# A change to a kernel

A Trainium2 kernel in raw Bass. Each change is traced through the code before it is run; then its result is given, and at the end why.

## The inputs

From the reference program:

~~~python
D_MODEL = 1024
BATCH = 1
SEQ = 256
DEPTH = 1
GRID_W = 64
CTX_LEN = 256
RET_HEADS = 8
RET_QK_DIM = 128
RET_V_DIM = 256
RET_QK = RET_HEADS * RET_QK_DIM
RET_V = RET_HEADS * RET_V_DIM
RET_CHUNK = 128
ROPE_BASE = 10000.0
CONV_DIM = D_MODEL
CONV_WIDTH = 31
N_BRANCHES = 2
N_GROUPS = 4
EXPERTS_PER_GROUP = 8
N_EXPERTS = N_GROUPS * EXPERTS_PER_GROUP
EXPERT_TOP_K = 2
EXPERT_FF = 512
LN_EPS = 1e-5
ALPHA = (2.0 * DEPTH) ** 0.25
BETA = (8.0 * DEPTH) ** -0.25
Q_OFF = 0
K_OFF = Q_OFF + RET_QK
V_OFF = K_OFF + RET_QK
G_OFF = V_OFF + RET_V
GLU_OFF = G_OFF + RET_V
GATE_OFF = GLU_OFF + 2 * CONV_DIM
IN_COLS = GATE_OFF + N_BRANCHES * D_MODEL
EPS = 1e-6
CHUNK = 128
GM_GROUPS = 8
GM_GROUP_DIM = 64
GM_WIDTH = GM_GROUPS * GM_GROUP_DIM
WINDOW = 128
Q_HEADS = 8
KV_HEADS = 2
Q_PER_KV = Q_HEADS // KV_HEADS
HEAD_DIM = 64
ATTN_WIDTH = Q_HEADS * HEAD_DIM
KV_WIDTH = KV_HEADS * HEAD_DIM
REL_BUCKETS = 32
REL_MAX_EXACT = REL_BUCKETS // 2
REL_MAX_DIST = 128
TOP_K = 2
def setup_inputs(seed=0):
    out = dict(first_inputs(seed))
    for name, value in second_inputs(seed + 1).items():
        if name != "x":
            out[name + "_2"] = value
    return out
def setup_inputs(seed=0):
    import zlib
    import numpy as np
    out = dict(_drawn_inputs(seed))
    spreads = {}
    factors = {'b_ada': 6.688,
     'b_in': 5.553,
     'conv_dw_b': 8.0,
     'conv_ln_g': 26.888,
     'conv_ln_b': 50.034,
     'b_conv_out': 39.945,
     'b_mix_out': 13.141,
     'b_router_grp': 23.813,
     'b_router_exp': 27.188,
     'ln2_b': 2.965,
     'attn_norm_g_2': 3.647,
     'gm_v_norm_g_2': 31.41,
     'gm_b_spatial_2': 20.75,
     'attn_sinks_2': 34.176,
     'router_group_b_2': 26.672,
     'router_expert_b_2': 31.264,
     'ln1_b': 3.247,
     'ffn_norm_g_2': 8.0,
     'router_group_w_2': 3.119,
     'router_expert_w_2': 3.538,
     'expert_w_gate_2': 2.738}
    for name, (base, spread) in spreads.items():
        noise = np.random.default_rng([zlib.crc32(name.encode()), seed]).standard_normal(out[name].shape)
        drawn = base * np.exp(spread * noise) if base else spread * noise
        out[name] = __import__('jax').numpy.asarray(drawn.astype(out[name].dtype))
    for name, factor in factors.items():
        out[name] = (out[name] * factor).astype(out[name].dtype)
    return out
~~~

## The kernel

This version passes the check below. Parts that the changes do not touch are left out, as marked.

~~~python
from contextlib import ExitStack
import numpy as np
import concourse.bass as bass
from concourse import mybir
F32 = mybir.dt.float32
ALU = mybir.AluOpType
ACT = mybir.ActivationFunctionType
AX = mybir.AxisListType
P = 128
D = 1024
L = 256
DT = D // P
LT = L // P
HEADS, DV = 8, 256
TAPS = 31
HALO = TAPS // 2
RING = 3
BLK = 4096
LN_EPS, RMS_EPS = 1e-5, 1e-6
KSCALE = 128 ** -0.5
ALPHA = 2.0 ** 0.25
GROUPS = 4
EXPERTS = (32, 16)
MEAN = ("conv", "ln1", "ln2")
SLOTS = 64
QH, HD = 8, 64
MASKED = -1e30
def columns(*parts):
    at, out = 0, {}
    for name, n in parts:
        out[name] = at
        at += n
    return out, at
VCOLS, NV = columns(("b_ada", 48), ("b_q", 8), ("b_k", 8), ("b_za", 8), ("b_zb", 8), ("b_gates", 16),
                    ("conv_b", 8), ("conv_g", 8), ("conv_lb", 8), ("b_conv", 8), ("b_mix", 8), ("ln1_g", 8),
                    ("ln1_b", 8), ("ln2_g", 8), ("ln2_b", 8), ("attn_g", 8), ("ffn_g", 8), ("final_g", 8),
                    ("taps", 8 * TAPS))
RCOLS, NR = columns(("decay", 16), ("rb0", 36), ("rb1", 20), ("sinks", 8), ("gm_g", 512))
CCOLS, NC = columns(("ident", 128), ("ones", 128), ("rot", 128), ("pick", 2), ("cos", 256), ("sin", 256), ("dpos", 512),
                    ("dneg", 512), ("ln2", 512), ("nfb", 512), ("mctx", 4), ("causal", 128), ("tri", 128), ("pcol", 1),
                    ("slot", 65), ("eps", 2))
def make_jobs():
    jobs, srcs = [], []
    for src, n, kinds in (("ada", 4, ["ada"]), ("glu", 4, ["cm8"]), ("k", 2, ["cm8", "tm8c"]),
                          ("q", 2, ["cm8"]), ("v", 4, ["tm8", "tm8c"]), ("ada", 8, ["ada"]), ("g", 4, ["tm8"]), ("gates", 4, ["cm8"]),
                          ("ret", 4, ["cm16"]), ("cout", 2, ["cm8"]), ("mix", 2, ["cm8"]),
                          ("u2", 1, ["cm8"]), ("v2", 1, ["tm8"]), ("q2", 1, ["cm8"]), ("kv2", 1, ["kv"]),
                          ("gates2", 4, ["cm8"]), ("pa", 1, ["cm4", "cm4"]), ("pb", 1, ["cm4", "cm4"]),
                          ("out2", 2, ["cm8"])):
        first = sum(x[0] == src for x in srcs)
        for b in range(first, first + n):
            for half, kind in enumerate(kinds):
                i = len(jobs)
                jobs.append(dict(src=src, b=b, kind=kind, half=half, w=len(srcs), i=i, pair=i % 2, use=i // 2))
            srcs.append((src, b))
    last_of = {j["w"]: j["i"] for j in jobs}
    return jobs, {(j["src"], j["b"], j["half"]): j for j in jobs}, srcs, last_of
def build(nc, a, stop=99, dbg=None):
    jobs, J, srcs, last_of = make_jobs()
    moe_w = [srcs.index(("u2", 0)), len(srcs)]
    with ExitStack() as ctx:
        def sb(name, shape):
            return ctx.enter_context(nc.sbuf_tensor(name, shape, F32))
        def sem(name):
            return ctx.enter_context(nc.semaphore(name))
# ... lines 66 to 72 left out
        RA = sb("RA", [P, 2 * DT, L])
# ... lines 74 to 77 left out
        V = sb("V", [P, 2 * DT, L])
        biasr = sb("biasr", [P, 2, 512])
        zpad = sb("zpad", [P, DT, L + 2 * HALO])
        conv = sb("conv", [P, DT, L])
        raw = sb("raw", [P, 4, L])
        Eqd = sb("Eqd", [P, 4, L])
# ... lines 84 to 99 left out
        rt = biasr[:, :, :].rearrange("p a n -> p (a n)")
        def flat(t):
            return t[:, :, :].rearrange("p a n -> p (a n)")
        xg = flat(raw)[:, 0:512]
        xts = flat(qd)[:, 0:512].rearrange("p (c m) -> p c m", c=4)
        hid, sg = qd[:, 2, :], Eqd[:, 0, :]
        hts = qd[:, 3, :].rearrange("p (c m) -> p c m", c=2)
        mw = flat(V)
        ys, S = mw[:, 0:512], mw[:, 512:768]
        Sk = mw[:, 768:1280].rearrange("p (k n) -> p k n", k=2)
# ... lines 110 to 113 left out
        G = mw[:, 3584:3712].rearrange("p (t n) -> p t n", t=LT)
        slotno = mw[:, 3712:3777]
        lgT = mw[:, 3780:4036]
        hot, rel = flat(Vc)[0:32, 0:384], flat(Vc)[0:32, 512:512 + QH]
        outside, relb = flat(Vc)[0:QH, 1024:1408], flat(Vc)[0:QH, 1536:1920]
        pT = flat(zpad)
        gu, aT, bT = conv[:, 0:4, :], conv[:, 4:8, :], Eqd
        q2, k2, v2 = RA[:, 0:4, :], RA[:, 4, :], RA[:, 5, :]
        ws = flat(S0s).rearrange("p (g t) -> p g t", g=8)
        warm = table[:, P - 1:P]
        tab = table[:, :].bitcast(mybir.dt.int32)
        ctxT, ucT = RA[:, 0:DT], RA[:, DT:2 * DT]
        Kct = flat(Kc).rearrange("p (a n) -> p a n", a=LT)
        Vct = flat(Vc).rearrange("p (a n) -> p a n", a=LT)
        Vt = flat(V).rearrange("p (a n) -> p a n", a=LT)
        On = flat(RA).rearrange("p (a n) -> p a n", a=LT)
        adaR = flat(raw).rearrange("p (a n) -> p a n", a=2)
        retT, gT, mT, SQ = Vc, V, kT, qT
        raw2 = flat(raw).rearrange("p (a n) -> p a n", a=LT)
        PP = [ctx.enter_context(nc.psum_tensor(f"PP{i}", [P, 4, L], F32)) for i in range(2)]
        MB = [ctx.enter_context(nc.psum_tensor(f"MB{i}", [P, 2, L], F32)) for i in range(4)]
        bank = [flat(PP[i // 2])[:, 512 * (i % 2):512 * (i % 2 + 1)] for i in range(4)]
        PPt = [p[:, :, :].rearrange("p a n -> p (a n)").rearrange("p (a n) -> p a n", a=LT) for p in PP]
        relb_d = nc.dram_tensor("relb_d", [QH, P, 384], F32, kind="Internal")
        RT, _ = columns(("lt", 72), ("gd", 8), ("e2", 2), ("gm", 2), ("gw", 2), ("cm", 2), ("eq", 16), ("c", 16), ("hg", 8),
# ... lines 139 to 143 left out
        def r_(name):
            return rt[:, RT[name]:RT[name] + widths[name]]
        def cst(name, n):
            return const[:, CCOLS[name]:CCOLS[name] + n]
        def col(name, t):
            return vec[:, VCOLS[name] + t:VCOLS[name] + t + 1]
        def rowc(name, n):
            return row[:, RCOLS[name]:RCOLS[name] + n]
        ident, ones, rotm = cst("ident", P), cst("ones", P), cst("rot", P)
        lg = lgs[:, 5, :]
        ld_c, ld_first, ld_rest, ld_x, ld_ctx, ld_wr = (sem(n) for n in ("ld_c", "ld_first", "ld_rest", "ld_x", "ld_ctx", "ld_wr"))
# ... lines 155 to 168 left out
        LN = {k: sem(f"ln_{k}") for k in ("in", "mean", "centred", "squared", "summed", "rooted", "divided", "out_a", "out_v")}
        STEPS = {"in": 2, "mean": 1, "centred": 2, "squared": 2, "summed": 1, "rooted": 1, "divided": 2, "out_a": 1, "out_v": 1}
        LN_BASE, done = {}, dict.fromkeys(STEPS, 0)
        for name in ("conv", "ln1", "ln2", "attn", "ffn", "final"):
            LN_BASE[name] = dict(done)
            for k, steps in STEPS.items():
                if (k not in ("mean", "centred") or name in MEAN) and (k, name) != ("in", "attn"):
                    done[k] += steps
        def ln_wait(eng, name, step, value):
            eng.wait_ge(LN[step], LN_BASE[name][step] + value)
# ... lines 179 to 181 left out
        for n in range(2):
            moe.append({k: sem(f"{k}{n}") for k in (
                "logits", "logits_kept", "logits_turned", "gexp_in", "eexp_in", "gexp_out", "eexp_out", "hot_ready", "ranks", "items_in",
                "items_ps", "items_ready", "u_turned", "u_rows", "diag_ready", "bc_ps", "bc_kept", "wg_full", "wu_full",
                "wd_full", "g_ready", "gathered", "xg_kept", "xt_ps", "xts_ready", "gate_done", "up_done", "down_done",
                "sg_ready", "hid_ready", "ht_ps", "ht_ready", "y_kept", "s_ready", "scattered", "acc_done", "step")})
        b2 = {k: sem(f"b2_{k}") for k in ("ld", "relb_ps", "relb_sb", "relb_dram", "relb_full", "vvar",
# ... lines 189 to 191 left out
        def out_wait(eng, name):
            ln_wait(eng, name, "out_a", 1)
            ln_wait(eng, name, "out_v", 1)
        def half_in(eng, name, half):
            if name == "attn":
                ln_wait(eng, "ln2", ("out_a", "out_v")[half], 1)
            else:
                ln_wait(eng, name, "in", half + 1)
        def ln_say(eng, ins, name, step, value):
            ins.then_inc(LN[step], 1)
            ln_wait(eng, name, step, value)
        def w_wait(eng, w):
            eng.wait_ge(w_full[w % RING], 16 * (w // RING + 1))
        def job_wait(eng, j):
            eng.wait_ge(job_done, j["i"] + 1)
        class Own:
            def __init__(self, eng, sem_):
                self.eng, self.sem, self.n = eng, sem_, 0
            def link(self, ins):
                self.n += 1
                ins.then_inc(self.sem, 1)
                self.eng.wait_ge(self.sem, self.n)
        def say(eng, ins, sem_, value):
            ins.then_inc(sem_, 1)
            eng.wait_ge(sem_, value)
        block = ctx.enter_context(nc.Block())
        locals_for_dbg = {"uT": uT[:, :, :], "hT": hT[:, :, :], "kT": kT[:, :, :], "qT": qT[:, :, :], "Kc": Kc[:, :, :],
                          "conv": conv[:, :, :], "V": V[:, 0:8, :], "Vc": Vc[:, 0:8, :], "On": RA[:, 0:8, :], "RA1": RA[:, 8:16, :],
                          "z": zpad[:, :, 0:256], "gT": V[:, 8:16, :]}
        @block.sync
        def _(sp):
            def load(w):
                src, b = srcs[w]
                if w >= RING and not moe_w[0] <= w < moe_w[0] + RING:
                    sp.wait_ge(job_done, last_of[w - RING] + 1)
                s = a["w_" + src]
                sp.dma_start(ring[:, w % RING, 0:s.shape[2]], s[b]).then_inc(w_full[w % RING], 16)
            def experts(n):
# ... lines 230 to 235 left out
                T = sp.value_load(tab[0:1, 64:65], min_val=EXPERTS[n], max_val=EXPERTS[n] + 8)
# ... lines 237 to 258 left out
            else:
                for half, out in enumerate(("out_a", "out_v")):
                    ln_wait(sp, "final", out, 1)
                    sp.dma_start(a["out"][:, 4 * half:4 * half + 4], uT[:, 4 * half:4 * half + 4, :]).then_inc(out_done, 16)
                sp.wait_ge(out_done, 32)
        @block.gpsimd
        def _(pool):
# ... lines 266 to 275 left out
            if stop > 4:
                pool.wait_ge(moe[0]["logits"], 1)
                pool.dma_start(flat(S0s), a["ws"].rearrange("s g t -> s (g t)")).then_inc(b2["ld"], 16)
                for g in range(8):
                    pool.dma_start(flat(Ph)[64 * (g % 2):64 * (g % 2) + 64, (g // 2) * P:(g // 2 + 1) * P],
# ... lines 281 to 291 left out
        def _(act):
# ... lines 293 to 307 left out
            def modulate(r, tiles, src, dst):
                for t in tiles:
                    ins = nc.scalar.activation(dst[:, t, :], src[:, t, :], ACT.Identity, bias=modT[:, r, t:t + 1],
                                               scale=modT[:, r, 8 + t:9 + t])
                ins.then_inc(u_ready, 1)
# ... lines 313 to 328 left out
            def raw_copy(r, src, b, bias):
                j = J[src, b, 0]
                job_wait(act, j)
                if r:
                    act.wait_ge(rope_done, r)
                else:
                    act.wait_ge(pair_free[1], J["glu", 3, 0]["use"] + 1)
                for i in range(4):
                    ins = nc.scalar.activation(raw[:, i, :], PP[j["pair"]][:, i, :], ACT.Identity,
                                               bias=col(bias, 4 * b + i))
                ins.then_inc(pair_free[j["pair"]], 1)
# ... lines 340 to 342 left out
            def decays(h):
                act.wait_ge(dec_arg, h + 1)
                dd = Ddec[:, 2 * (h % 2):2 * (h % 2) + 2, :]
                nc.scalar.activation(dd, dd, ACT.Exp).then_inc(dec_ready, 1)
            def q_exps(h):
                if h >= 2:
                    act.wait_ge(q_decayed, h - 1)
                else:
                    act.wait_ge(rope_done, 4)
                for d in range(2):
                    ins = nc.scalar.activation(Eqd[:, 2 * (h % 2) + d, :], nfb[:, d * L:(d + 1) * L], ACT.Exp,
                                               scale=lg[:, 8 * d + h:8 * d + h + 1])
                ins.then_inc(eq_ready, 1)
            def s0_copy(h):
                act.wait_ge(s0_ps, h + 1)
                if h >= 2:
                    act.wait_ge(o_ps, h - 1)
                nc.scalar.activation(S0s[:, 2 * (h % 2):2 * (h % 2) + 2, :], MB[0][:, :, :], ACT.Copy).then_inc(s0_sb, 1)
            def o_copy(h):
                act.wait_ge(o_ps, h + 1)
                nc.scalar.activation(On[:, :, h * DV:(h + 1) * DV], MB[2 + h % 2][:, :, :], ACT.Copy).then_inc(o_kept, 1)
# ... lines 364 to 376 left out
            def turned_copy(b):
                act.wait_ge(ret_turned, b + 1)
                for q in range(2):
                    ins = nc.scalar.activation(retT[:, 4 * b + 2 * q:4 * b + 2 * q + 2, :], MB[2 * (b % 2) + q][:, :, :],
                                               ACT.Copy)
                ins.then_inc(ret_kept, 1)
# ... lines 383 to 396 left out
            def squares(name, src):
                eps = 0 if name in MEAN else 1
                for half in range(2):
                    if name in MEAN:
                        ln_wait(act, name, "centred", half + 1)
                    else:
                        half_in(act, name, half)
                    h = slice(4 * half, 4 * half + 4)
                    nc.scalar.activation(SQ[:, h, :], src[:, h, :], ACT.Square).then_inc(LN["squared"], 1)
                nc.scalar.activation(warm, cst("eps", 1), ACT.Sqrt)
                ln_wait(act, name, "summed", 1)
                nc.scalar.activation(rs[:, :], MB[1][:, 0, :], ACT.Sqrt, bias=cst("eps", 2)[:, eps:eps + 1]).then_inc(LN["rooted"], 1)
            def gains(name, dst, scale, bias):
                ln_wait(act, name, "divided", 1)
                for t in range(4):
                    ins = nc.scalar.activation(dst[:, t, :], dst[:, t, :], ACT.Identity, scale=scale(t), bias=bias(t))
                ln_say(act, ins, name, "out_a", 1)
            squares("conv", conv)
            for half, out in enumerate(("out_a", "out_v")):
                ln_wait(act, "conv", "divided", half + 1)
                for t in range(4 * half, 4 * half + 4):
                    ins = nc.scalar.activation(conv[:, t, :], conv[:, t, :], ACT.Silu, scale=col("conv_g", t), bias=col("conv_lb", t))
                ln_say(act, ins, "conv", out, 1)
            if stop > 2:
                squares("ln1", hT)
                ln_wait(act, "ln1", "divided", 1)
                for t in range(4):
                    ins = nc.scalar.activation(uT[:, t, :], hT[:, t, :], ACT.Identity, bias=fold[:, 1, t:t + 1],
                                               scale=fold[:, 0, t:t + 1])
                ins.then_inc(LN["out_a"], 1)
            def route_and_experts(n):
                m = moe[n]
                cols = GROUPS + EXPERTS[n]
                act.wait_ge(m["logits"], 1)
                act.wait_ge(m["y_kept"], 1)
                nc.scalar.activation(lgT[0:cols, :], MB[2][0:cols, 0, :], ACT.Copy).then_inc(m["logits_kept"], 1)
                for t in range(LT):
                    act.wait_ge(m["u_turned"], t + 1)
                    ins = nc.scalar.activation(Kct[:, t, :], flat(PP[t]), ACT.Copy)
                ins.then_inc(m["u_rows"], 1)
                act.wait_ge(m["gexp_in"], 1)
                nc.scalar.activation(r_("gd"), r_("gd"), ACT.Exp).then_inc(m["gexp_out"], 1)
                act.wait_ge(m["eexp_in"], 1)
                nc.scalar.activation(r_("e2"), r_("e2"), ACT.Exp).then_inc(m["eexp_out"], 1)
                def keep(done, value, out, src, ready, **kw):
                    act.wait_ge(m[done], value)
                    nc.scalar.activation(out, src, ACT.Copy, **kw).then_inc(m[ready], 1)
                def keep_rows(value):
                    keep("gathered", value, xg, bank[3], "xg_kept")
                def keep_turned(value):
                    keep("xt_ps", value, xts, bank[0].rearrange("p (c m) -> p c m", c=4), "xts_ready")
                keep_rows(1)
                act.wait_ge(m["bc_ps"], 1)
                nc.scalar.activation(placer, bank[1].rearrange("p (k n) -> p k n", k=2), ACT.Copy, scale=float(D))
                nc.scalar.activation(weightr, bank[2].rearrange("p (k n) -> p k n", k=2), ACT.Copy, scale=float(D)
                                     ).then_inc(m["bc_kept"], 1)
                keep_turned(1)
                act.wait_ge(m["items_ready"], 1)
                T = act.value_load(tab[0:1, 64:65], min_val=EXPERTS[n], max_val=EXPERTS[n] + 8)
                with act.Fori(0, T) as i:
                    act.wait_ge(m["gate_done"], i + 1)
                    act.wait_ge(m["hid_ready"], i + 1)
                    nc.scalar.activation(sg, bank[0][:, 0:L], ACT.Silu).then_inc(m["sg_ready"], 1)
                    keep_rows(i + 2)
                    keep_turned(i + 2)
                    keep("ht_ps", i + 1, hts, bank[1][:, L:2 * L].rearrange("p (c m) -> p c m", c=2), "ht_ready")
            if stop > 3:
                route_and_experts(0)
            if stop > 4:
                squares("ln2", hT)
                gains("ln2", hT, lambda t: col("ln2_g", t), lambda t: col("ln2_b", t))
                squares("attn", hT)
                gains("attn", uT, lambda t: col("attn_g", t), lambda t: 0.0)
                act.wait_ge(b2["relb_sb"], 1)
                act.dma_start(relb_d.ap(), relb[:, None, :].broadcast_to([QH, P, 384])).then_inc(b2["relb_dram"], 16)
                def copy_job(src, out, func, b=0, **kw):
                    j = J[src, b, 0]
                    job_wait(act, j)
                    say(act, nc.scalar.activation(out, PP[j["pair"]][:, :, :], func, **kw), pair_free[j["pair"]], j["use"] + 1)
# ... lines 476 to 485 left out
                for qb in range(2):
# ... lines 487 to 492 left out
                    for q in range(4 if qb else 2):
                        ins = nc.scalar.activation(pT[:, q * 512:(q + 1) * 512], flat(MB[q]), ACT.Copy)
                    ins.then_inc(b2["p_kept"], 1)
                    if not qb:
                        copy_job("gates2", gT[:, 8:12, :], ACT.Sigmoid, 2)
                squares("ffn", hT)
                gains("ffn", uT, lambda t: col("ffn_g", t), lambda t: 0.0)
            if stop > 5:
                route_and_experts(1)
                squares("final", hT)
                gains("final", uT, lambda t: col("final_g", t), lambda t: 0.0)
            if dbg is not None:
                act.sem_inc(dbg_fin, 1)
        @block.tensor
        def _(pe):
            def job(j):
                w_wait(pe, j["w"])
                if j["use"]:
                    pe.wait_ge(pair_free[j["pair"]], j["use"])
                W, out, kind = ring[:, j["w"] % RING, :], PP[j["pair"]], j["kind"]
                if kind == "ada":
                    for k in range(DT):
                        at = 32 * (k % 4)
                        ins = pe.matmul(out[at:at + 32, 0:2, :].rearrange("p a n -> p (a n)"), sT[:, k, :],
                                        W[:, k * 512:(k + 1) * 512], start=k < 4, stop=k >= 4, tile_position=(0, at))
                elif kind in ("cm8", "cm4", "cm16"):
                    K = int(kind[2:])
                    X = {"cm8": {"mix": mT, "cout": conv, "out2": mT}.get(j["src"], uT), "cm16": retT,
                         "cm4": {"pa": conv[:, 4:8], "pb": Eqd}.get(j["src"])}[kind]
                    width = 4096 // K
                    for c in range(2 if K == 16 else 4):
                        at = c * P + (512 * j["half"] if K == 4 else 0)
                        for k in range(K):
                            ins = pe.matmul(out[:, c, :], W[:, k * width + at:k * width + at + P], X[:, k, :],
                                            start=k == 0, stop=k == K - 1)
                elif kind in ("tm8", "tm8c"):
                    X = ucT if kind == "tm8c" else uT
                    for t in range(LT):
                        for k in range(DT):
                            ins = pe.matmul(out[:, 2 * t:2 * t + 2, :].rearrange("p a n -> p (a n)"),
                                            X[:, k, t * P:(t + 1) * P], W[:, k * 512:(k + 1) * 512], start=k == 0,
                                            stop=k == DT - 1)
                elif kind == "kv":
                    for k in range(DT):
                        pe.matmul(out[:, 0, :], W[:, k * 256:k * 256 + P], uT[:, k, :], start=k == 0, stop=k == DT - 1)
                    for t in range(LT):
                        for k in range(DT):
                            ins = pe.matmul(out[:, 2, t * P:(t + 1) * P], uT[:, k, t * P:(t + 1) * P],
                                            W[:, k * 256 + P:(k + 1) * 256], start=k == 0, stop=k == DT - 1)
                ins.then_inc(job_done, 1)
            def turn_ada(b):
                pe.wait_ge(ada_kept, b + 1)
                for c in range(4):
                    ins = pe.matmul(PP[J["ada", b, 0]["pair"]][:, 2, 2 * c:2 * c + 2], adaR[:, b % 2, c * P:(c + 1) * P],
                                    cst("pick", 2), start=True, stop=True)
                ins.then_inc(ada_turned, 1)
            pe.wait_ge(silu_c, 1)
# ... lines 550 to 560 left out
            def rotate(r):
                j = J["kq"[r // 2], r % 2, 0]
                pe.wait_ge(pair_free[j["pair"]], j["use"] + 1)
                if r:
                    pe.wait_ge(rope_done, r)
                for q in range(2):
                    ins = pe.matmul(MB[q][:, :, :].rearrange("p a n -> p (a n)"), rotm,
                                    raw[:, 2 * q:2 * q + 2, :].rearrange("p a n -> p (a n)"), start=True, stop=True)
                ins.then_inc(raw_rot, 1)
            for b in range(2):
# ... lines 571 to 580 left out
            def scores(h):
# ... lines 582 to 596 left out
                for m in range(LT):
                    ins = pe.matmul(MB[1][:, m, :], kT[:, h, m * P:(m + 1) * P], qT[:, h, :], start=True, stop=True)
                ins.then_inc(sc_ps, 1)
            def mix_head(h):
# ... lines 601 to 605 left out
                o, q = MB[2 + h % 2], 2 * (h % 2)
                for t in range(LT):
                    for m in range(LT):
                        pe.matmul(o[:, t, :], Ph[:, q + m, t * P:(t + 1) * P], Vt[:, m, h * DV:(h + 1) * DV],
                                  start=m == 0, stop=False)
                    for d in range(2):
                        ins = pe.matmul(o[:, t, :], qd[:, q + d, t * P:(t + 1) * P], S0s[:, q + d, :], start=False,
                                        stop=d == 1)
                ins.then_inc(o_ps, 1)
            scores(0)
            for h in range(HEADS):
                if h + 1 < HEADS:
                    scores(h + 1)
                job(J["ada", 4 + h, 0])
                mix_head(h)
                turn_ada(4 + h)
            def turn_ret(b):
                pe.wait_ge(ret_ready, b + 1)
                if b >= 2:
                    pe.wait_ge(ret_kept, b - 1)
                for i in range(4):
                    for t in range(LT):
                        ins = pe.transpose(MB[2 * (b % 2) + i // 2][:, i % 2, t * P:(t + 1) * P],
                                           On[:, t, b * 512 + i * P:b * 512 + (i + 1) * P], ident)
                ins.then_inc(ret_turned, 1)
            for b in range(4):
                job(J["g", b, 0])
                if b:
                    turn_ret(b - 1)
            job(J["gates", 0, 0])
            turn_ret(3)
            for b in range(1, 4):
                job(J["gates", b, 0])
            def mean_sums(name, src):
                for k in range(DT):
                    if k % 4 == 0:
                        half_in(pe, name, k // 4)
                    ins = pe.matmul(MB[0][:, 0, :], ones, src[:, k, :], start=k == 0, stop=k == DT - 1)
                ins.then_inc(LN["mean"], 1)
            def square_sums(name):
                for k in range(DT):
                    if k % 4 == 0:
                        ln_wait(pe, name, "squared", k // 4 + 1)
                    ins = pe.matmul(MB[1][:, 0, :], ones, SQ[:, k, :], start=k == 0, stop=k == DT - 1)
                ins.then_inc(LN["summed"], 1)
            pe.wait_ge(ret_kept, 4)
            mean_sums("conv", conv)
            job(J["ret", 0, 0])
            job(J["ret", 1, 0])
            square_sums("conv")
            job(J["ret", 2, 0])
            job(J["ret", 3, 0])
            out_wait(pe, "conv")
            for b in range(2):
                job(J["cout", b, 0])
            pe.wait_ge(mix_in, 2)
            for b in range(2):
                job(J["mix", b, 0])
            if stop > 2:
                mean_sums("ln1", hT)
                square_sums("ln1")
            def route_and_experts(n):
                m, E = moe[n], EXPERTS[n]
                cols = GROUPS + E
                pe.wait_ge(ld_wr, 32)
                for k in range(DT):
                    if k % 4 == 0:
                        ln_wait(pe, ("ln1", "ffn")[n], ("out_a", "out_v")[k // 4], 1)
                    at = 64 * (k % 2)
                    ins = pe.matmul(MB[2][at:at + cols, 0, :], wr[n][:, k, :], uT[:, k, :], start=k < 2, stop=k >= DT - 2,
                                    tile_position=(0, at))
                ins.then_inc(m["logits"], 1)
                def turn_u(t):
                    pe.wait_ge(pair_free[t], J_uses[n][t])
                    for k in range(DT):
                        ins = pe.transpose(flat(PP[t])[:, k * P:(k + 1) * P], uT[:, k, t * P:(t + 1) * P], ident)
                    ins.then_inc(m["u_turned"], 1)
                pe.wait_ge(m["logits_kept"], 2)
                for t in range(LT):
                    ins = pe.transpose(MB[2][:, 1, t * P:(t + 1) * P], lgT[:, t * P:(t + 1) * P], ident)
                ins.then_inc(m["logits_turned"], 1)
                turn_u(0)
                turn_u(1)
                pe.wait_ge(m["hot_ready"], 1)
                M, tri = r_("M"), cst("tri", P)
                pe.matmul(MB[3][:, 0, 0:E], tri, M[:, 0:E], start=True, stop=True)
                pe.matmul(MB[3][:, 0, E:2 * E], tri, M[:, E:2 * E], start=True, stop=False)
                pe.matmul(MB[3][:, 0, E:2 * E], ones, M[:, 0:E], start=False, stop=True)
                for t in range(LT):
                    ins = pe.matmul(MB[3][:, 0, 2 * E:3 * E], ones, M[:, t * E:(t + 1) * E], start=t == 0, stop=t == 1)
                ins.then_inc(m["ranks"], 1)
                pe.wait_ge(m["items_in"], 1)
                pe.transpose(MB[3][0:1, 1, 0:P], r_("item"), ident).then_inc(m["items_ps"], 1)
                def gather():
                    for t in range(LT):
                        for g in range(2):
                            ins = pe.matmul(bank[3][SLOTS * g:SLOTS * (g + 1), :], G[:, t, :], Kct[:, t, g * 512:(g + 1) * 512],
                                            start=t == 0, stop=t == 1, tile_position=(0, SLOTS * g))
                    ins.then_inc(m["gathered"], 1)
                def turn_rows():
                    for c in range(4):
                        ins = pe.transpose(bank[0][:, c * P:(c + 1) * P], xg[:, c * P:(c + 1) * P], ident)
                    ins.then_inc(m["xt_ps"], 1)
                def scatter(ks, done=None):
                    for k in ks:
                        g = slice(SLOTS * (k // 4), SLOTS * (k // 4 + 1))
                        ins = pe.matmul(MB[k // 2][:, k % 2, :], ys[g, (k % 4) * P:(k % 4 + 1) * P], S[g, :], start=False,
                                        stop=done == "acc_done" and k % 2 == 1, tile_position=(SLOTS * (k // 4), 0))
                        if done is not None and k in ks[-2:]:
                            ins.then_inc(m[done], 1)
# ... lines 716 to 719 left out
                for v in range(2):
                    ins = pe.matmul(bank[1 + v], ones, diag[:, v].rearrange("p q n -> p (q n)"), start=True, stop=True)
                ins.then_inc(m["bc_ps"], 1)
                pe.wait_ge(m["xg_kept"], 1)
# ... lines 724 to 727 left out
                for q in range(4):
                    pe.matmul(flat(MB[q]), ys[:, 0:P], ys, start=True, stop=False)
                pe.wait_ge(m["bc_kept"], 1)
                T = pe.value_load(tab[0:1, 64:65], min_val=EXPERTS[n], max_val=EXPERTS[n] + 8)
                with pe.Fori(0, T) as i:
                    def gate_or_up(q, done):
                        for k in range(DT):
                            for g in range(2):
                                ins = pe.matmul(bank[q][SLOTS * g:SLOTS * (g + 1), 0:L],
                                                xts[:, k % 4, SLOTS * (k // 4):SLOTS * (k // 4 + 1)],
                                                ring[:, q, k * 512 + g * 256:k * 512 + (g + 1) * 256], start=k == 0,
                                                stop=k == DT - 1, tile_position=(0, SLOTS * g))
                        ins.then_inc(m[done], 1)
                    pe.wait_ge(m["xts_ready"], i + 1)
                    pe.wait_ge(m["wg_full"], i * 16 + 16)
                    gate_or_up(0, "gate_done")
                    pe.wait_ge(m["g_ready"], i + 2)
                    gather()
                    pe.wait_ge(m["wu_full"], i * 16 + 16)
                    gate_or_up(1, "up_done")
                    pe.wait_ge(m["xg_kept"], i + 2)
                    pe.wait_ge(m["sg_ready"], i + 1)
                    turn_rows()
                    pe.wait_ge(m["y_kept"], i + 1)
                    pe.wait_ge(m["s_ready"], i + 1)
                    scatter((0, 4, 1, 5))
                    pe.wait_ge(m["hid_ready"], i + 2)
                    for c in range(2):
                        ins = pe.transpose(bank[1][:, L + c * P:L + (c + 1) * P], hid[:, c * P:(c + 1) * P], ident)
                    ins.then_inc(m["ht_ps"], 1)
                    scatter((2, 6, 3, 7), "scattered")
                    pe.wait_ge(m["wd_full"], i * 16 + 16)
                    pe.wait_ge(m["ht_ready"], i + 1)
                    for k in range(4):
                        for g in range(2):
                            ins = pe.matmul(bank[2][SLOTS * g:SLOTS * (g + 1), :],
                                            hts[:, k % 2, SLOTS * (k // 2):SLOTS * (k // 2 + 1)],
                                            ring[:, 2, k * D + g * 512:k * D + (g + 1) * 512], start=k == 0, stop=k == 3,
                                            tile_position=(0, SLOTS * g))
                    ins.then_inc(m["down_done"], 1)
                pe.wait_ge(m["y_kept"], T + 1)
                pe.wait_ge(m["s_ready"], T + 1)
                scatter((0, 4, 1, 5, 2, 6, 3, 7), "acc_done")
            J_uses = [[0, 0], [0, 0]]
            for n in range(2):
                for j in jobs:
                    if j["w"] < moe_w[n]:
                        J_uses[n][j["pair"]] = j["use"] + 1
            if stop > 3:
                route_and_experts(0)
            if stop > 4:
                mean_sums("ln2", hT)
                square_sums("ln2")
                square_sums("attn")
                pe.wait_ge(b2["ld"], 16 * 12)
                pe.matmul(flat(MB[2])[0:QH, 0:384], rel, hot, start=True, stop=True).then_inc(b2["relb_ps"], 1)
                out_wait(pe, "attn")
                for n in ("u2", "v2", "q2", "kv2", "gates2"):
                    job(J[n, 0, 0])
                pe.wait_ge(b2["v_ready"], 1)
                pe.wait_ge(b2["ws_ready"], 1)
                for g in range(8):
                    for c in range(LT):
                        ins = pe.matmul(MB[g // 4][64 * (g % 2):64 * (g % 2) + 64, (g // 2) % 2, c * P:(c + 1) * P],
                                        raw2[:, c, g * 64:(g + 1) * 64], ws[:, g, :], start=True, stop=True,
                                        tile_position=(0, 64 * (g % 2)))
                ins.then_inc(b2["sp_ps"], 1)
                def attn_scores(qb):
                    if qb:
                        pe.wait_ge(b2["b_ready"], 1)
                    else:
                        pe.wait_ge(b2["a_ready"], 1)
                        j = J["kv2", 0, 0]
                        pe.wait_ge(pair_free[j["pair"]], j["use"] + 1)
                    per = 2 if qb else 4
                    for h in range(QH):
                        at = 64 * (h // 4)
                        ins = pe.matmul(flat(MB[h // per])[:, (h % per) * (512 // per):(h % per + 1) * (512 // per)],
                                        q2[at:at + 64, h % 4, qb * P:(qb + 1) * P], k2[at:at + 64, 0:(qb + 1) * P],
                                        start=True, stop=True, tile_position=(at, 0))
                    ins.then_inc(b2["sc_ps"], 1)
                def attn_turn(qb):
                    pe.wait_ge(b2["p_ready"], qb + 1)
                    i = 0
                    for h in range(QH):
                        for kb in range(0 if qb else 1, 2):
                            ins = pe.transpose(flat(MB[i // 4])[:, (i % 4) * P:(i % 4 + 1) * P], Kc[:, h, kb * P:(kb + 1) * P], ident)
                            i += 1
                    ins.then_inc(b2["p_turned"], 1)
                def attn_out(qb):
                    pe.wait_ge(b2["p_kept"], qb + 1)
                    n = qb + 1
                    for h in range(QH):
                        for kb in range(n):
                            ins = pe.matmul(flat(MB[0])[64 * (h % 2):64 * (h % 2) + 64, (h // 2) * P:(h // 2 + 1) * P],
                                            v2[:, kb * P + 64 * (h // 4):kb * P + 64 * (h // 4) + 64],
                                            pT[:, (h * n + kb) * P:(h * n + kb + 1) * P], start=kb == 0, stop=kb == n - 1,
                                            tile_position=(0, 64 * (h % 2)))
                    ins.then_inc(b2["b_ps"], 1)
# ... lines 827 to 841 left out
                for b in range(2):
                    job(J["out2", b, 0])
                square_sums("ffn")
            if stop > 5:
                route_and_experts(1)
                square_sums("final")
            if dbg is not None:
                pe.sem_inc(dbg_fin, 1)
        @block.vector
        def _(dve):
            V_ = nc.vector
            own = Own(dve, dve_own)
            link = own.link
            def evac(j, ins):
                say(dve, ins, pair_free[j["pair"]], j["use"] + 1)
            dve.wait_ge(ld_first, 32)
            def modulation(b):
                dve.wait_ge(ada_turned, b + 1)
                j = J["ada", b, 0]
                T = PP[j["pair"]][:, 2, 0:8].rearrange("p (c r) -> p c r", r=2)
# ... lines 862 to 875 left out
            def keep_ada(b):
                job_wait(dve, J["ada", b, 0])
                if b >= 2:
                    dve.wait_ge(ada_turned, b - 1)
                say(dve, V_.tensor_copy(adaR[:, b % 2, :], PPt[J["ada", b, 0]["pair"]][:, 0, :]), ada_kept, b + 1)
# ... lines 881 to 916 left out
            def rope(r):
                dst = (kT, qT)[r // 2][:, 4 * (r % 2):4 * (r % 2) + 4, :]
                cos4, sin2 = (cst(n, L).unsqueeze(1).to_broadcast([P, k, L]) for n, k in (("cos", 4), ("sin", 2)))
                dve.wait_ge(raw_rot, r + 1)
                V_.tensor_tensor(Eqd[:, :, :], raw[:, :, :], cos4, ALU.mult)
                for q in range(2):
                    ins = V_.tensor_tensor(dst[:, 2 * q:2 * q + 2, :], MB[q][:, :, :], sin2, ALU.mult)
                link(ins)
                say(dve, V_.tensor_tensor(dst, dst, Eqd[:, :, :], ALU.add), rope_done, r + 1)
            def with_bias(j, n, dst):
                job_wait(dve, j)
                dve.wait_ge(bias_full[n % 2], 16 * (n // 2 + 1))
                evac(j, V_.tensor_tensor(dst, PPt[j["pair"]], biasr[:, n % 2, :].unsqueeze(1).to_broadcast([P, LT, 512]), ALU.add))
            def convolve(t):
                tap = [col("taps", t * TAPS + k) for k in range(TAPS)]
                link(V_.tensor_scalar(conv[:, t, :], zpad[:, t, 0:L], tap[0], col("conv_b", t), ALU.mult, ALU.add))
                for k in range(1, TAPS):
                    ins = V_.scalar_tensor_tensor(conv[:, t, :], zpad[:, t, k:k + L], tap[k], conv[:, t, :], ALU.mult, ALU.add)
                    if k < TAPS - 1 or t < DT - 1:
                        link(ins)
                    else:
                        ln_say(dve, ins, "conv", "in", 1)
                        dve.sem_inc(LN["in"], 1)
            for b in range(2):
# ... lines 941 to 945 left out
            def decay(h):
                q = 2 * (h % 2)
                f = Ddec[:, q:q + 2, :].rearrange("p a n -> p (a n)")
                link(V_.scalar_tensor_tensor(f, cst("dpos", 512), lg[:, h:h + 1], cst("ln2", 512), ALU.mult, ALU.add))
                say(dve, V_.scalar_tensor_tensor(f, cst("dneg", 512), lg[:, 8 + h:9 + h], f, ALU.mult, ALU.add), dec_arg, h + 1)
            def decay_k(h):
                if h >= 2:
                    dve.wait_ge(s0_ps, h - 1)
                for d in range(2):
                    for m in range(LT):
                        ins = V_.tensor_scalar(k4[:, 4 * (h % 2) + 2 * d + m, :], Kct[:, m, h * P:(h + 1) * P],
                                               wctx[:, m, d, h:h + 1], KSCALE, ALU.mult, ALU.mult)
                ins.then_inc(k_decayed, 1)
            def decay_q(h):
                q = 2 * (h % 2)
                if h >= 2:
                    dve.wait_ge(o_ps, h - 1)
                dve.wait_ge(eq_ready, h + 1)
                V_.tensor_tensor(qd[:, q:q + 2, :], Eqd[:, q:q + 2, :], qT[:, h, :].unsqueeze(1).to_broadcast([P, 2, L]),
                                 ALU.mult).then_inc(q_decayed, 1)
# ... lines 966 to 977 left out
            def stats(h):
                dve.wait_ge(o_kept, h + 1)
                for t in range(LT):
                    ins = V_.bn_stats(bst[:, t, :], On[:, t, h * DV:(h + 1) * DV])
                link(ins)
                for t in range(LT):
                    ins = V_.bn_aggr(mv[:, t, h, :], bst[:, t, :])
                say(dve, ins, o_stat, h + 1)
# ... lines 986 to 1018 left out
            def centre(name, src):
                ln_wait(dve, name, "mean", 1)
                for half in range(2):
                    h = slice(4 * half, 4 * half + 4)
                    V_.tensor_tensor(src[:, h, :], src[:, h, :], MB[0][:, 0:1, :].to_broadcast([P, 4, L]), ALU.subtract
                                     ).then_inc(LN["centred"], 1)
            def divide(name, src, dst):
                ln_wait(dve, name, "rooted", 1)
                if name in MEAN:
                    ln_wait(dve, name, "centred", 2)
                link(V_.reciprocal(rs[:, :], rs[:, :]))
                for half in range(2):
                    h = slice(4 * half, 4 * half + 4)
                    ln_say(dve, V_.tensor_tensor(dst[:, h, :], src[:, h, :], rs[:, :].unsqueeze(1).to_broadcast([P, 4, L]),
                                                 ALU.mult), name, "divided", half + 1)
            def gains(name, src, dst, scale, bias):
                for t in range(4, DT):
                    if bias is None:
                        ins = V_.tensor_scalar(dst[:, t, :], src[:, t, :], scale(t), None, ALU.mult)
                    else:
                        ins = V_.tensor_scalar(dst[:, t, :], src[:, t, :], scale(t), bias(t), ALU.mult, ALU.add)
                ln_say(dve, ins, name, "out_v", 1)
            def ret(b):
                j = J["ret", b, 0]
                job_wait(dve, j)
                g3 = J["gates", 3, 0]
                dve.wait_ge(pair_free[g3["pair"]], g3["use"] + 1)
                evac(j, V_.tensor_tensor(mT[:, 2 * b:2 * b + 2, :], PP[j["pair"]][:, 0:2, :], gT[:, 2 * b:2 * b + 2, :], ALU.mult))
# ... lines 1047 to 1074 left out
            def first_of(out, val, top, n):
                eq, c = (r_(x).rearrange("p (t n) -> p t n", t=LT)[:, :, 0:n] for x in ("eq", "c"))
                link(V_.tensor_tensor(eq, val, top.unsqueeze(2).to_broadcast([P, LT, n]), ALU.is_equal))
                link(V_.scalar_tensor_tensor(c, eq, -64.0, cst("slot", n).unsqueeze(1).to_broadcast([P, LT, n]), ALU.mult, ALU.add))
                link(V_.tensor_reduce(r_("cm"), c, AX.X, ALU.min))
                link(V_.tensor_tensor(out, c, r_("cm").unsqueeze(2).to_broadcast([P, LT, n]), ALU.is_equal))
            def route(n):
                m, E = moe[n], EXPERTS[n]
                EG = E // GROUPS
# ... lines 1084 to 1146 left out
                def rows_of_item(linked):
                    linked(V_.tensor_tensor(Ek, slotno[:, 0:SLOTS].unsqueeze(1).to_broadcast([P, 4, SLOTS]),
                                            pos.unsqueeze(2).to_broadcast([P, 4, SLOTS]), ALU.is_equal))
                    V_.tensor_tensor(G, Ek[:, 0:2], Ek[:, 2:4], ALU.add).then_inc(m["g_ready"], 1)
# ... lines 1151 to 1167 left out
                T = dve.value_load(tab[0:1, 64:65], min_val=E, max_val=E + 8)
                with dve.Fori(0, T) as i:
                    steps = [0]
                    def linked(ins):
                        steps[0] += 1
                        ins.then_inc(m["step"], 1)
                        dve.wait_ge(m["step"], i * 4 + steps[0])
# ... lines 1175 to 1178 left out
                    dve.wait_ge(m["up_done"], i + 1)
                    V_.tensor_tensor(hid, bank[1][:, 0:L], sg, ALU.mult).then_inc(m["hid_ready"], 1)
                    dve.wait_ge(m["scattered"], i * 2 + 2)
                    for k in range(2):
# ... lines 1183 to 1185 left out
                    dve.wait_ge(m["down_done"], i + 1)
                    V_.tensor_copy(ys, bank[2]).then_inc(m["y_kept"], 1)
                dve.wait_ge(m["acc_done"], 2)
                for k in range(DT):
# ... lines 1190 to 1202 left out
            if stop > 4:
# ... lines 1204 to 1219 left out
                link(ins)
                out_wait(dve, "attn")
                say(dve, V_.tensor_scalar(rs[:, 0:2], mv[:, :, 0, 1], RMS_EPS, None, ALU.add), b2["vvar"], 1)
                dve.wait_ge(b2["vstd"], 1)
# ... lines 1224 to 1290 left out
def blocks(w, width=512):
    K, N = w.shape
    return np.ascontiguousarray(w.reshape(K // P, P, N // width, width).transpose(2, 1, 0, 3)).reshape(N // width, P, -1)
def tiles(x):
    n = x.shape[-1] // P
    return np.ascontiguousarray(np.moveaxis(x.reshape(-1, n, P), (0, 1, 2), (2, 1, 0)))
def bucket(dist):
    large = 16 + (np.log(np.maximum(dist, 1).astype(np.float32) / np.float32(16)) / np.float32(np.log(8.0)) * np.float32(16)).astype(np.int32)
    return np.where(dist < 16, dist, np.minimum(large, 31))
# ... lines 1300 to 1302 left out
    def put(name, value):
        value = np.asarray(value, f).reshape(P, -1)
        c[:, CCOLS[name]:CCOLS[name] + value.shape[1]] = value
# ... lines 1306 to 1332 left out
def layout(i):
# ... lines 1334 to 1357 left out
    for n, (x, y, z) in enumerate((("w_exp_gate", "w_exp_up", "w_exp_down"), ("expert_w_gate_2", "expert_w_up_2", "expert_w_down_2"))):
        E = EXPERTS[n]
# ... lines 1360 to 1382 left out
def kernel(**inputs):
    import concourse.bacc as bacc
    from concourse.bass_utils import run_bass_kernel_spmd
    nc = bacc.Bacc("TRN2", target_bir_lowering=False, num_devices=1)
    arrays = layout(inputs)
    a = {n: nc.dram_tensor(f"in_{n}", x.shape, mybir.dt.from_np(x.dtype), kind="ExternalInput").ap() for n, x in arrays.items()}
    a["out"] = nc.dram_tensor("out", (P, DT, L), F32, kind="ExternalOutput").ap()
    build(nc, a)
    r = run_bass_kernel_spmd(nc, [{f"in_{n}": x for n, x in arrays.items()}], core_ids=[0])
    out = r.results[0]["out"]
    return np.ascontiguousarray(out.transpose(2, 1, 0)).reshape(1, L, D)
~~~

## The check

Each version is built for the chip and then run in the instruction-level simulator with its race detector on. The run must end, and the outputs must be finite and agree with the reference within bounds. A version can fail by a data race, a semaphore race, a deadlock, NaN or inf, wrong values, a read of memory that it has not written, or a refusal by the build. The simulator fills memory that was never written with NaN and refuses most reads of bytes that still belong to an earlier tile.

## Change 1, to the kernel above

~~~diff
--- before.py
+++ after.py
@@ -21,6 +21,7 @@
 ALPHA = 2.0 ** 0.25
 GROUPS = 4
 EXPERTS = (32, 16)
+MEAN_WAIT, SQUARE_WAIT, GAIN_WAIT, ATTN_WAIT = 7, 9, 24, 24
 MEAN = ("conv", "ln1", "ln2")
 SLOTS = 64
 QH, HD = 8, 64
@@ -636,13 +637,20 @@
             turn_ret(3)
             for b in range(1, 4):
                 job(J["gates", b, 0])
+            def keep_clock(n):
+                for _ in range(n):
+                    pe.matmul(MB[3][:, 1, 0:P], ident, ones, start=True, stop=True)
             def mean_sums(name, src):
+                if name != "conv":
+                    keep_clock(MEAN_WAIT)
                 for k in range(DT):
                     if k % 4 == 0:
                         half_in(pe, name, k // 4)
                     ins = pe.matmul(MB[0][:, 0, :], ones, src[:, k, :], start=k == 0, stop=k == DT - 1)
                 ins.then_inc(LN["mean"], 1)
             def square_sums(name):
+                if name != "conv":
+                    keep_clock({"attn": ATTN_WAIT}.get(name, SQUARE_WAIT))
                 for k in range(DT):
                     if k % 4 == 0:
                         ln_wait(pe, name, "squared", k // 4 + 1)
@@ -667,6 +675,7 @@
             def route_and_experts(n):
                 m, E = moe[n], EXPERTS[n]
                 cols = GROUPS + E
+                keep_clock(GAIN_WAIT)
                 pe.wait_ge(ld_wr, 32)
                 for k in range(DT):
                     if k % 4 == 0:
@@ -780,6 +789,7 @@
                 square_sums("ln2")
                 square_sums("attn")
                 pe.wait_ge(b2["ld"], 16 * 12)
+                keep_clock(GAIN_WAIT - 4)
                 pe.matmul(flat(MB[2])[0:QH, 0:384], rel, hot, start=True, stop=True).then_inc(b2["relb_ps"], 1)
                 out_wait(pe, "attn")
                 for n in ("u2", "v2", "q2", "kv2", "gates2"):
~~~

### Trace

1. The hunks in order.
 - Constants: `MEAN_WAIT, SQUARE_WAIT, GAIN_WAIT, ATTN_WAIT = 7, 9, 24, 24`.
 - `keep_clock(n)`: n matmuls into `MB[3][:, 1, 0:P]`, operands `ident` and `ones`, start and stop both True, no semaphore.
 - `mean_sums` and `square_sums`: the call sits before their waits, except for "conv".
 - `route_and_experts(n)`: 24 calls ahead of `ld_wr`.
 - After `b2["ld"]`: 20 calls ahead of the `rel` matmul into `MB[2]`.

2. Operand legality. `ident` and `ones` are 128-column slices of `const` in SBUF. The result is 128 by 128 fp32, 512 bytes within one 2 KiB bank. `ident` already feeds the earlier `turn_ret` transposes, and `ones` already feeds `mean_sums("conv", conv)`, so both are loaded before the first new call. Nothing is illegal here.

3. What does `MB[3]` mean to others? `MB[i]` is `[P, 2, L]` fp32, 2 x 256 x 4 = 2048 bytes, one bank. `start=True` clears the has_written bits of that whole bank for all four quadrants, as the Trainium skill's PSUM page states. Each call site must therefore find `MB[3]` without an open group and without a pending reader.

4. Site "ln1". The last printed earlier writer of `MB[3]` is `turn_ret(3)` (2*(3%2)+1 = 3). Its reader is `turned_copy(3)`, which raises `ret_kept` to 4. The queue passes `pe.wait_ge(ret_kept, 4)` before `mean_sums("conv", conv)`, ahead of the first new call. The conv sums use `MB[0]` and `MB[1]`; the jobs use `PP`. The 7 and then 9 matmuls meet no reader. The clear also does not touch `MB[0]` or `MB[1]`, which are other banks.

5. Site `route_and_experts(0)`, 24 matmuls. Logits go to `MB[2]`; `MB[3]` is next written by `ranks` on the same queue, with its own `start=True`. No other engine has been given `MB[3]` since `ret_kept`. This site closes.

6. Does the expert loop leave `MB[3]` in use? Before the loop, `pe.matmul(flat(MB[q]), ys[:, 0:P], ys, start=True, stop=False)` opens all four banks. `scatter` then adds into `MB[k // 2][:, k % 2, :]`. The first k is 0, giving `MB[0][:, 0]`; a middle k is 5, giving `MB[2][:, 1]`; the last is k=7, giving `MB[3][:, 1]`. The final `scatter((0, 4, 1, 5, 2, 6, 3, 7), "acc_done")` increments on k=3 and k=7, so `acc_done` becomes 2 when k=7 completes.

7. Who reads that result? On the Vector queue, `dve.wait_ge(m["acc_done"], 2)` is followed by `for k in range(DT):`. The loop body is partly left out, but `acc_done` has no other printed purpose, and the accumulators can leave PSUM only through Vector or Scalar. k=7 lies in `MB[3][:, 1, 0:256]`. These reads start only after `acc_done` reaches 2.

8. What does TensorE do meanwhile? `route_and_experts(0)` ends at that scatter, and with `stop=99` the next call is `mean_sums("ln2", hT)`. Before the change its first act was `half_in(pe, name, 0)`, a wait on LN "in", so it could not touch PSUM before the residual work announced a half. Now `keep_clock(MEAN_WAIT)` comes ahead of that wait. Seven matmuls issue straight behind k=7 and write `MB[3][:, 1, 0:128]`.

9. Could some line hold them? The matmuls carry no wait, and the last waits on this queue are `y_kept` and `s_ready` at T+1, both satisfied before the final scatter. Queue order places the dummies after the scatter but says nothing about the Vector reads. `half_in` follows the dummies, too late. The write and the Vector read of the k=7 accumulator are unordered. The dummy writes 1.0 everywhere (identity times ones), so 128 tokens of tile 7 can be lost. The Trainium skill's PSUM page also makes a TensorE write against a VectorE access in one bank and quadrant a collision, whichever bytes each touches.

10. Remaining sites.
 - `square_sums("ln2")` and "attn": they follow `mean_sums("ln2")`, which waits on both LN "in" halves, so no new reader appears.
 - The 20 calls before `rel`: `MB[3]` has no printed user there.
 - `square_sums("ffn")`: `MB[3]` held turned probabilities, copied before `p_kept`, which `attn_out` awaits.
 - `square_sums("final")`: directly behind the second `acc_done` scatter, so step 9 repeats there with 9 matmuls.

11. The new matmuls neither increment nor wait, so no semaphore count changes and no cycle arises. First to be met is the unordered overwrite of `MB[3][:, 1, 0:128]` at "ln2", present on every schedule because no edge exists; wrong values would be its consequence, and "final" repeats it. The forecast is a data race on PSUM.

Verdict before the run: it fails with a data race (chance of passing: 4 in 100).

### Result

The version failed with a data race.

~~~text
PsumBankConflict: PSUM bank conflict (core 0): DVE READ(MB3) and the earlier PE WRITE(MB3) both use PSUM bank 7, partitions 0-31, and nothing orders them: the earlier instruction is PE instruction #3149 and engine DVE is only synchronized with PE instructions through #3142.
Prior Instruction I-2329 :  PE Matmult out=[dt.float32@MB3_set+256:[[512, 128], [1, 128]]] in=[dt.float32@const_set+128:[[3274, 128], [1, 128]], dt.float32@const_set:[[3274, 128], [1, 128]]] start_tensor_calc=True stop_tensor_calc=True tile_size=(128, 128) tile_position=(0, 0) 
Current Instruction I-4370 : DVE TensorScalarPtr out=[dt.float32@hT_set+1536:[[2048, 128], [1, 256]]] in=[dt.float32@MB3_set:[[512, 128], [1, 256]], dt.float32@modT_set+46:[[96, 128], [1, 1]], dt.float32@hT_set+1536:[[2048, 128], [1, 256]]] op0=AluOpType.mult reverse0=False op1=AluOpType.add reverse1=False apply_transpose=False is_tensor_scalar_addr=False is_scalar_tensor_tensor=True is_tensor_tensor_scan=False negate_second_output=False 
~~~

## Trying a fix

Steps 8 and 9 found this fault: the earlier write is the last of seven `keep_clock(MEAN_WAIT)` matmuls, #3143 to #3149, while Vector knows TensorE only through #3142, the `acc_done` scatter. Step 10's "final" repeats it. Both sites need a target whose readers TensorE has already awaited: `bank[2]`, released by `y_kept`.

~~~diff
--- before.py
+++ after.py
@@ -638,10 +638,11 @@
             for b in range(1, 4):
                 job(J["gates", b, 0])
-            def keep_clock(n):
+            def keep_clock(n, after_experts=False):
+                out = bank[2][:, 0:P] if after_experts else MB[3][:, 1, 0:P]
                 for _ in range(n):
-                    pe.matmul(MB[3][:, 1, 0:P], ident, ones, start=True, stop=True)
+                    pe.matmul(out, ident, ones, start=True, stop=True)
             def mean_sums(name, src):
                 if name != "conv":
-                    keep_clock(MEAN_WAIT)
+                    keep_clock(MEAN_WAIT, name == "ln2")
                 for k in range(DT):
                     if k % 4 == 0:
@@ -651,5 +652,5 @@
             def square_sums(name):
                 if name != "conv":
-                    keep_clock({"attn": ATTN_WAIT}.get(name, SQUARE_WAIT))
+                    keep_clock({"attn": ATTN_WAIT}.get(name, SQUARE_WAIT), name == "final")
                 for k in range(DT):
                     if k % 4 == 0:
~~~

The dummies behind each expert block now write `bank[2]`. Its last printed reader, the Vector copy into `ys`, is awaited by `y_kept` at T + 1 before the final scatter, and later jobs restart that bank on the same queue. The accumulators in `MB` stay untouched until Vector has read them. No count or allocation changes. The remaining risk is a reader in a left-out line, at `bank[2]` or at the other `MB[3]` sites, which looks small. Chance of passing: 91 in 100.

The patched version passed the check.

The run reports no unordered access on the paths it executed with both targets moved to `bank[2]`; no run tested the "final" hunk alone, and the patched version was not run on a chip. The patch cures the fault: it changes where the dummies write, adds no wait and gives up no overlap. That PE #3142 is the `acc_done` scatter is inferred from the count of seven, since the message does not name it. That no left-out line reads `bank[2]` beside the dummies rests on the passing run, not on the printed code.

## Why change 1 failed

The rule is that of the Trainium skill's PSUM page: guard by bank × quadrant, not address. Before the change, the waits of `half_in` at "ln2", and those on "squared" at "final", came ahead of TensorE's next writes to `MB`; the Vector lines that raise LN "in" behind the reads are left out. A chip (none was run) can be harmed: an overlap raises `PSUM_COLLISION`, and dummies that finish early overwrite columns 0 to 127 of `MB[3][:, 1]` before the k=7 read.

The trace in hindsight. The forecast was right, and steps 8 and 9 decided it. The message names the k=6 read, in other columns of the bank than the dummy's; step 9's "whichever bytes each touches" covers it.

Step 9 is likely false in "writes 1.0 everywhere": the `ones` sums are subtracted as the mean, and `placer` undoes the factor with `scale=float(D)`, so the dummy likely writes 1/1024 in every element (the lines that fill the constant are left out).

Step 7 rested on a left-out loop body; the message settles that Vector reads `MB3`. The second place, "final", is moved to `bank[2]` in the patched version. Step 5 tested only n=0.

To carry over. When filler matmuls are placed ahead of an existing wait, check that the wait was not what kept TensorE out of that PSUM bank while another engine still has to read or write any column of it in the same quadrants.
